# A change to a kernel

A Trainium2 kernel in raw Bass. Each change is traced through the code before it is run; then its result is given, and at the end why.

## The inputs

From the reference program:

~~~python
D_MODEL = 2048
BATCH = 1
SEQ = 256
DEPTH = 1
MEM_LEN = 256
GRID_W = 64
N_MIXERS = 4
GROUP_W = D_MODEL // N_MIXERS
ML_HEADS = 4
ML_DH = GROUP_W // ML_HEADS
ML_CHUNK = 64
ML_CONV = 3
HG_HEADS = 4
HG_DK = GROUP_W // HG_HEADS
HG_CHUNK = 16
FN_GROUPS = 4
FN_CH = GROUP_W // FN_GROUPS
NA_HEADS = 8
NA_DH = GROUP_W // NA_HEADS
NA_KH = 8
NA_KW = 16
XA_HEADS = 4
XA_DH = D_MODEL // XA_HEADS
MOE_GROUPS = 4
MOE_PER_GROUP = 8
MOE_EXPERTS = MOE_GROUPS * MOE_PER_GROUP
MOE_TOPK = 2
MOE_FF = D_MODEL // 4
MOE_BLOCK = 128
EPS = 1e-6
F32 = jnp.float32
IN_SIZES = (GROUP_W, GROUP_W, GROUP_W, GROUP_W, 4 * ML_HEADS,
            GROUP_W, GROUP_W, GROUP_W, GROUP_W, GROUP_W,
            GROUP_W,
            GROUP_W, GROUP_W, GROUP_W)
IN_W = 13 * GROUP_W + 4 * ML_HEADS
kernel_name = 'hybrid_parallel_heads_hmoe_encoder'
_drawn_inputs = setup_inputs
def setup_inputs(seed: int = 0) -> dict:
    key = jax.random.key(seed)
    ks = jax.random.split(key, 24)
    nrm = lambda k, shape, scale: jax.random.normal(k, shape, F32) * scale
    gain = lambda k, shape: 1.0 + 0.02 * jax.random.normal(k, shape, F32)
    gate_base = jnp.tile(jnp.concatenate([jnp.zeros((ML_HEADS,), F32), jnp.linspace(3.0, 6.0, ML_HEADS, dtype=F32)]), 2)
    dsc = D_MODEL ** -0.5
    return {
        'x': nrm(ks[0], (BATCH, SEQ, D_MODEL), 1.0),
        'mem': nrm(ks[1], (BATCH, MEM_LEN, D_MODEL), 1.0),
        'norm_mix': gain(ks[2], (DEPTH, D_MODEL)),
        'norm_cross': gain(ks[3], (DEPTH, D_MODEL)),
        'norm_ffn': gain(ks[4], (DEPTH, D_MODEL)),
        'norm_final': gain(ks[5], (D_MODEL,)),
        'norm_mem': gain(ks[6], (D_MODEL,)),
        'w_in': nrm(ks[7], (DEPTH, D_MODEL, IN_W), dsc),
        'mlstm_conv': nrm(ks[8], (DEPTH, ML_CONV, 2 * GROUP_W), ML_CONV ** -0.5),
        'mlstm_gate_bias': gate_base[None, :] + nrm(ks[9], (DEPTH, 4 * ML_HEADS), 0.1),
        'hgrn_lower_bound': nrm(ks[10], (DEPTH, GROUP_W), 0.1),
        'na_rpb': nrm(ks[11], (DEPTH, NA_HEADS, 2 * NA_KH - 1, 2 * NA_KW - 1), 0.05),
        'group_gain': gain(ks[12], (DEPTH, D_MODEL)),
        'w_out': nrm(ks[13], (DEPTH, D_MODEL, D_MODEL), dsc),
        'xa_wq': nrm(ks[14], (DEPTH, D_MODEL, D_MODEL), dsc),
        'xa_wk': nrm(ks[15], (DEPTH, D_MODEL, D_MODEL), dsc),
        'xa_wv': nrm(ks[16], (DEPTH, D_MODEL, D_MODEL), dsc),
        'xa_wo': nrm(ks[17], (DEPTH, D_MODEL, D_MODEL), dsc),
        'moe_router_group': nrm(ks[18], (DEPTH, D_MODEL, MOE_GROUPS), dsc),
        'moe_router_expert': nrm(ks[19], (DEPTH, D_MODEL, MOE_EXPERTS), dsc),
        'moe_w1': nrm(ks[20], (DEPTH, MOE_EXPERTS, D_MODEL, MOE_FF), dsc),
        'moe_w3': nrm(ks[21], (DEPTH, MOE_EXPERTS, D_MODEL, MOE_FF), dsc),
        'moe_w2': nrm(ks[22], (DEPTH, MOE_EXPERTS, MOE_FF, D_MODEL), MOE_FF ** -0.5),
    }
def setup_inputs(seed=0):
    import zlib
    import numpy as np
    out = dict(_drawn_inputs(seed))
    spreads = {}
    factors = {'norm_cross': 8.0, 'norm_final': 7.543, 'norm_mem': 8.0, 'na_rpb': 2.695, 'norm_ffn': 8.0}
    for name, (base, spread) in spreads.items():
        noise = np.random.default_rng([zlib.crc32(name.encode()), seed]).standard_normal(out[name].shape)
        drawn = base * np.exp(spread * noise) if base else spread * noise
        out[name] = jnp.asarray(drawn.astype(out[name].dtype))
    for name, factor in factors.items():
        out[name] = (out[name] * factor).astype(out[name].dtype)
    return out
~~~

## The kernel

This version passes the check below. Parts that the changes do not touch are left out, as marked.

~~~python
from contextlib import ExitStack
import numpy as np
import concourse.bass as bass
from concourse import mybir
ALU = mybir.AluOpType
ACT = mybir.ActivationFunctionType
AX = mybir.AxisListType
F32 = mybir.dt.float32
I32 = mybir.dt.int32
U32 = mybir.dt.uint32
U8 = mybir.dt.uint8
F32R = mybir.dt.float32r
P = 128
D = 2048
KT = D // P
T = 256
NT = T // P
GW = 512
NH = 4
CH = 4
# ... lines 21 to 23 left out
NE = 32
NG = 4
PG = NE // NG
# ... lines 27 to 32 stand in the diff
EPS = 1e-6
GRID_W = 64
NA_H = 8
NA_D = 64
# ... lines 37 to 40 left out
XA_D = D // XA_H
NEG = -1.0e30
LOWEST = -3.0e38
W_IN = [
    ("mq", True, 0, 1.0), ("mk", True, 512, 1.0), ("mv", False, 1024, 1.0), ("mo", False, 1536, 1.0),
    ("hq", True, 2064, 1.0), ("hff", True, 2576, 1.0), ("hfb", True, 3088, 1.0), ("hi", False, 3600, 1.0),
    ("hg", False, 4112, 1.0), ("fu", True, 4624, 1.0), ("nq", True, 5136, NA_D ** -0.5), ("nk", True, 5648, 1.0),
# ... lines 48 to 50 left out
G_IN = len(W_IN)
# ... lines 52 to 80 left out
    before = (c[:, None] < c[None, :]) * 1.0
# ... lines 82 to 117 left out
def load_order():
    order = []
# ... lines 120 to 148 left out
def program(nc, ins, out, dbg=None):
    dbg = dbg or {}
    with ExitStack() as ctx:
# ... lines 152 to 156 left out
        arena = Arena(sb("arena", [P, 202 * 256]))
        extra = Arena(sb("extra", [P, 16 * 256]))
# ... lines 159 to 165 left out
        st = sb("stats", [P, 64])
        hmask = sb("hmask", [P, 2 * (HG_LEVELS - 1) * P], U8).rearrange("p (d l t) -> p d l t", d=2, t=P)
        ps = ctx.enter_context(nc.psum_tensor("ps", [P, 8, 512], F32))
# ... lines 169 to 229 left out
        down_ev, pick = arena(101.5, 512), arena(200, T)
        fgain, sq_out = arena(56, D), arena(152, 1024)
        hn = arena(64, NT, D)
        hg = arena(120, NT, D)
        DONE = ((0, 0), (1, 0), (0, 1), (1, 1))
        sel = arena(103.5, NT, EB)
        xe = [arena(48, KT, EB), arena(50, KT, EB)]
        sg, hT = arena(201.5, ECH, EB), arena(201, ECH, EB)
# ... lines 238 to 241 left out
        before, ones = routec[:, 0:P], routec[:, P:2 * P]
# ... lines 243 to 263 left out
        slot_kib = [kib + 8 * k for kib in (202, 104, 120, 152, 184, 80, 16, 32, 136, 168) for k in range(0, 2, UNIT)]
        order = load_order()
        unit_of = {unit: at for at, unit in enumerate(order)}
# ... lines 267 to 273 stand in the diff
            first = i - i % UNIT
            return unit_of[(n, m, first)] % len(slot_kib) if isinstance(n, int) and n < NE else last_units[(m, first)]
        def piece(n, m, i, many=1):
# ... lines 277 to 282 stand in the diff
            if len(shape) == 2:
                return vv.rearrange("p (a b) -> p a b", b=shape[1])
            if len(shape) == 3:
                return vv.rearrange("p (a b c) -> p a b c", b=shape[1], c=shape[2])
            return vv
        S = {}
        for n in ["xt_in0", "xt_in1", "x0_in", "x_in", "mem_in", "mem_t_in", "front_in", "cmix_in", "cdft_in", "cmask_in", "wg_in",
                  "bias_in0", "bias_in1", "wr_in", "fgain_in", "out_done",
# ... lines 291 to 295 left out
                  "hp_act", "hp_dve", "h_sub", "h_exp", "h_mulq", "h_mulk", "h_pe", "h_cp", "h_o", "h_oev",
                  "na_s", "na_m", "na_max", "na_p", "na_r", "na_t", "na_tev", "na_o", "na_y", "y_done",
                  "xs_pe", "xs_max", "xs_p", "xs_diag", "xs_t", "xs_tev", "xs_o", "xs_oa", "xs_od",
# ... lines 299 to 305 stand in the diff
        block = ctx.enter_context(nc.Block())
        w_src = {G_WK: "xa_wk", G_WV: "xa_wv", G_WO: "w_out", G_WQ: "xa_wq", G_XO: "xa_wo"}
        g1, g3, g2 = ins["moe_w1"][0], ins["moe_w3"][0], ins["moe_w2"][0]
        def split_chunk(g, i):
            return g * NCH + i, w_hi[0 if g < G_WO else 1]
        def dense_chunk(g, i):
            if g < G_IN:
                w, c0 = ins["w_in"][0], W_IN[g][2]
            else:
                base = G_IN + 4 * ((g - G_IN) // 4)
                w, c0 = ins[w_src[base]][0], 512 * (g - base)
            return w[i * CH * P:(i + 1) * CH * P, c0:c0 + 512].rearrange("(c p) n -> p c n", p=P)
        def of_expert(w, e):
            return w[e] if isinstance(e, int) else w[bass.ds(e, 1)].rearrange("a k n -> (a k) n")
        def expert_rows(e, m, i, many):
            if m < 2:
                return of_expert((g1, g3)[m], e).rearrange("(p k) n -> p k n", k=KT)[:, ECH * i:ECH * (i + many), :]
            rows_ = of_expert(g2, e).rearrange("(p c) d -> p c d", c=ECH)
            return rows_[:, i:i + many, :] if many > 1 else rows_[:, i, :]
        @block.sync
        def _(sp):
# ... lines 327 to 355 left out
            used = ("up_used0", "up_used1", "dn_used")
            def load_unit(at):
                n, m, i = order[at]
                parts, many = (2, 1) if at in IN_PARTS else (1, UNIT)
                for k in range(parts):
                    if at >= len(slot_kib):
                        was_n, was_m, was_i = order[at - len(slot_kib)]
# ... lines 363 to 369 stand in the diff
            load_dense(G_WO)
            sp.wait_ge(S["chunk_used"], G_WO * NCH)
            sp.dma_start(h, ins["x"][0].rearrange("(j p) d -> p j d", p=P)).then_inc(S["x_in"], 16)
# ... lines 373 to 382 left out
            for m in range(2):
                load_dense(G_XO + 2 + m)
                for at in (2 * m + 1, 2 * m + 2):
                    load_unit(at)
# ... lines 387 to 389 left out
            sp.wait_ge(S["chunk_used"], (G_XO + 4) * NCH)
            for at in range(7, len(order)):
# ... lines 392 to 402 stand in the diff
                for j in range(NT):
                    sp.wait_ge(S["fin_dve"], k * NT + (j + 1))
                    sp.wait_ge(S["fin_act"], k * NT + (j + 1))
                    sp.dma_start(out[0, j * P:(j + 1) * P, :], hg[:, j, :]).then_inc(S["out_done"], 16)
# ... lines 407 to 416 left out
        def _(pool):
# ... lines 418 to 420 left out
            for s in range(2 * HG_LEVELS):
# ... lines 422 to 424 left out
                pool.wait_ge(S["h_exp"], s + 1)
                if s >= 1:
# ... lines 427 to 444 stand in the diff
            def turn(n, src, part=range(KT // 2)):
                for kk in part:
# ... lines 447 to 573 left out
            last_in = lambda i: dense_split(G_IN - 1, W_IN[-1][1], split[G_IN], part=[i])
# ... lines 575 to 607 left out
            for s in range(2 * HG_LEVELS):
# ... lines 609 to 617 left out
                for hd in range(NH):
                    if lev < HG_LEVELS - 2:
                        for u in range(NT):
                            for half in range(2):
                                own = slice(half * 64, half * 64 + 64)
                                t_ = qk[:, hd, u * P + half * 64:u * P + half * 64 + 64]
                                last = mm(bank(b0 + u, NH, P)[own, hd, own], t_, t_, start=True, stop=True)
                    elif lev < HG_LEVELS - 1:
                        for u in range(NT):
                            t_ = qk[:, hd, u * P:(u + 1) * P]
# ... lines 628 to 807 left out
            def gather(n):
# ... lines 809 to 813 left out
                else:
                    pe.wait_ge(S["pick_all"], n - 1 if isinstance(n, int) else n)
# ... lines 816 to 819 left out
            def rank_rows(n):
                if not isinstance(n, int):
                    pe.wait_ge(S["xe_dve"], n + 1)
                elif n + 1 < NE:
                    pe.wait_ge(S["xe_dve"], n + 2)
                else:
                    pe.wait_ge(S["pick_all"], n)
                for j in range(NT):
                    of = rank1[:, n, j:j + 1] if isinstance(n, int) else over_rank[:, j:j + 1]
                    last = mm(ps[:, 5, j * P:(j + 1) * P], of.to_broadcast([P, P]), ident, start=True, stop=True)
                last.then_inc(S["row_pe"], 1)
            def arrived(n, m, i):
                if isinstance(n, int) and n < NE:
                    return 16 * landed[unit_of[(n, m, i - i % UNIT)]]
                return (n + (1 - NE + loads[slot_of(n, m, i)])) * 16
            def up(n, m, i, par):
# ... lines 836 to 840 left out
                pe.wait_ge(s_slot[slot_of(n, m, i)], arrived(n, m, i))
                for c in range(ECH):
                    last = mm(ps[EB * c:EB * (c + 1), m, :], xe[par][:, ECH * i + c, :], piece(n, m, i)[:, c, :],
                              start=(i == 0), stop=(i == ECH - 1))
                last.then_inc(S["up_used0" if m == 0 else "up_used1"], 1)
            def sums(n):
                if not (isinstance(n, int) and n == 0):
                    pe.wait_ge(S["e_h"], n)
                for m in range(2):
                    pe.wait_ge(S["ev_g" if m == 0 else "ev_u"], n + 1)
                    for c in range(ECH):
                        for own in HALVES:
                            last = mm(bank(2 + m, ECH, EB)[own, c, :], up_ev[:, m, c * P + own.start:c * P + own.stop], stack,
                                      start=True, stop=True)
                    last.then_inc(S["sum_g" if m == 0 else "sum_u"], 1)
            def down(n, i):
# ... lines 857 to 867 stand in the diff
                last.then_inc(S["dn_used"], 1)
            def comb(n, q, b0=6, behind=0, at=None):
# ... lines 870 to 877 stand in the diff
                    last = mm(ps[:, b0 + b, :], pick[rows_, j * P:(j + 1) * P], down_ev[rows_, :], start=True, stop=True)
                last.then_inc(S["c_pe"], 1)
            def products(n):
                sums(n)
                rank_rows(n)
                for i in range(ECH):
                    down(n, i)
            def block_n(n, back, par, then=True, counts=False):
                if counts:
                    pe.wait_ge(S["r_dve"], 4)
                    mm(ps[:, 7, 0:2 * OVB], ones, flat(ov_rhs), start=True, stop=True).then_inc(S["r_pe"], 1)
                if back is not None:
                    products(back)
                    if then:
                        gather(n + 1)
                for i in range(ECH):
                    up(n, 0, i, par)
                if back is None and then:
                    gather(n + 1)
                for i in range(ECH):
                    up(n, 1, i, par)
                    if back is not None:
                        comb(back, i)
            def finish_n(n):
                products(n)
                for q in range(4):
                    comb(n, q, 6 - 6 * (q % 2), 1, DONE[q])
            gather(0)
# ... lines 906 to 917 stand in the diff
        @block.scalar
        def _(act):
            fn = nc.scalar.activation
            steps, calls = [0], [0]
            def step(ins_):
                steps[0] += 1
                ins_.then_inc(S["act_step"], 1)
                act.wait_ge(S["act_step"], steps[0])
            def sqrt_table():
                fn(st[:, 60:61], ident[:, 0:1], ACT.Sqrt)
            def exp_table():
                fn(st[:, 60:61], ident[:, 0:1], ACT.Exp)
            def squares(src, to):
                sqrt_table()
                step(fn(to, src[:, 0, :], ACT.Square, accum_out=st[:, 0:1]))
                fn(to, src[:, 1, :], ACT.Square, accum_out=st[:, 1:2]).then_inc(S["sq_act"], 1)
            def rsqrt(w):
                calls[0] += 1
                act.wait_ge(S["var_dve"], calls[0])
                fn(st[:, 16:16 + w], st[:, 8:8 + w], ACT.Sqrt).then_inc(S["rs_act"], 1)
# ... lines 938 to 956 left out
            def high(g, part):
                for i in part:
# ... lines 959 to 962 left out
                    for u in range(2):
                        fn(hi_ring[(2 * n + u) % 4][:], ring_a[i][:, 2 * u:2 * u + 2, :], ACT.Copy).then_inc(S["w_hi"], 1)
            def dense_out(g, dst, scale=1.0):
# ... lines 966 to 968 left out
                fn(dst, ps[:, 2 * (g % 2), :] if len(dst.shape) == 2 else bank(2 * (g % 2), NH, P), ACT.Copy, scale=scale).then_inc(S["proj_a"], 1)
# ... lines 970 to 1020 left out
            def memory_hi(part):
                for n in part:
                    act.wait_ge(S["m_gain"], n + 1)
                    fn(split["mem"][0][:, CH * n:CH * (n + 1), :], mem_t[:, CH * n:CH * (n + 1), :], ACT.Copy).then_inc(S["m_hi"], 1)
            gates_f = [flat(buf[name]) for name in ("hff", "hfb")]
            for g in range(G_IN + 1):
# ... lines 1027 to 1030 left out
                if g == G_ML - 1:
                    act.wait_ge(S["gate_dve"], 3)
                    fn(gr[:, 2:4, :], gr[:, 2:4, :], ACT.Exp, scale=-1.0).then_inc(S["gate_act"], 1)
# ... lines 1034 to 1051 left out
                if g == G_IN - 1:
                    memory_hi((2, 3))
                    act.wait_ge(S["fn_pe"], 1)
                    fn(fa[:, 0].rearrange("p g c n -> p (g c n)"), flat(ps[:, 4:6, :]), ACT.Copy).then_inc(S["fn_act"], 1)
                    high(g, (2,))
                    act.wait_ge(S["yv_mo"], 1)
                    for j in range(NT):
                        fn(ysq[:, j, :], yml[:, j, :], ACT.Square, accum_out=st[:, j:j + 1]).then_inc(S["yv_sq"], 1)
                    for w in range(2):
                        fn(flat(htmp[w]), gates_f[w], ACT.Abs).then_inc(S["hp_act"], 1)
                    for w in range(2):
                        act.wait_ge(S["hp_act"], w + 1)
                        fn(flat(htmp[w]), flat(htmp[w]), ACT.Exp, scale=-1.0).then_inc(S["hp_act"], 1)
# ... lines 1065 to 1070 left out
                    fn(yfn[:, 0, :], ps[:, 6, :], ACT.Copy).then_inc(S["fn_act"], 1)
# ... lines 1072 to 1074 left out
                    for j in range(NT):
                        fn(ysq[:, j, :], yfn[:, j, :], ACT.Square, accum_out=st[:, 2 + j:3 + j]).then_inc(S["yv_sq"], 1)
# ... lines 1077 to 1085 left out
            fn(st[:, 24:28], st[:, 16:20], ACT.Exp, scale=-0.5).then_inc(S["yv_exp"], 1)
# ... lines 1087 to 1098 left out
            fn(y[:, 0, GW:2 * GW], ps[:, 4, :], ACT.Copy).then_inc(S["h_oev"], 1)
            for m in range(NA_H // 2 * NT):
# ... lines 1101 to 1106 left out
                for u in range(2):
                    fn(npr[:, u, :], ns[:, u, :], ACT.Exp, bias=st[:, 52 + u:53 + u], accum_out=st[:, 54 + u:55 + u]).then_inc(S["na_p"], 1)
# ... lines 1109 to 1113 left out
                fn(npt.rearrange("p u s t -> p (u s t)"), ps[:, 5, :], ACT.Copy).then_inc(S["na_tev"], 1)
# ... lines 1115 to 1145 left out
            def xa_exp(hd):
# ... lines 1147 to 1149 left out
                for j in range(NT):
                    fn(xp[hd][:, j, :], bank(4 + hd, NT, T)[:, j, :], ACT.Exp, bias=st[:, 52 + j:53 + j], scale=st[:, 62 + j:63 + j],
                       accum_out=st[:, 54 + j:55 + j]).then_inc(S["xs_p"], 1)
            def xa_turned(hd):
                act.wait_ge(S["xs_t"], hd + 1)
                fn(flat(xpt[hd]), ps[:, 4 + hd, :], ACT.Copy).then_inc(S["xs_tev"], 1)
            def xa_out_hi(hd):
                b0 = 2 - 2 * (hd % 2)
                act.wait_ge(S["xs_o"], hd + 1)
                fn(split[G_XO][0][:, 4 * hd:4 * hd + 4, :].rearrange("p c t -> p (c t)"), flat(ps[:, b0:b0 + 2, :]), ACT.Copy).then_inc(S["xs_oa"], 1)
# ... lines 1160 to 1179 left out
            def part_square(n, j):
                fn(arena(200, 512), h[:, j, GW * n:GW * (n + 1)], ACT.Square, accum_out=st[:, 44 + 4 * j + n:45 + 4 * j + n]).then_inc(S["sq_part"], 1)
# ... lines 1182 to 1201 left out
            def root_of(j):
                calls[0] += 1
                act.wait_ge(S["var_dve"], calls[0])
                fn(st[:, 16 + j:17 + j], st[:, 8 + j:9 + j], ACT.Sqrt).then_inc(S["rs_act"], 1)
            def normalised(j):
                act.wait_ge(S["rms_dve"], 2 + j)
                fn(hn[:, j, :], h[:, j, :], ACT.Copy, scale=st[:, 40 + j:41 + j]).then_inc(S["hn_act"], 1)
# ... lines 1209 to 1223 left out
            for j in range(NT):
                step(fn(gexp, logit[:, j, 0:NG], ACT.Exp, bias=negm[:, j:j + 1], scale=st[:, 40 + j:41 + j], accum_out=gsum[:, j:j + 1]))
            act.wait_ge(S["r_dve"], 3)
            fn(vdif, vdif, ACT.Exp).then_inc(S["r_act"], 1)
            def up_out(n, m):
                act.wait_ge(S["up_used0" if m == 0 else "up_used1"], n * ECH + ECH)
                if not (isinstance(n, int) and n == 0):
                    act.wait_ge(S["sum_g" if m == 0 else "sum_u"], n)
                fn(up_ev[:, m, :].rearrange("p (c q) -> p c q", c=ECH), ps[:, m, :].rearrange("p (q c) -> p c q", c=ECH), ACT.Copy).then_inc(S["ev_g" if m == 0 else "ev_u"], 1)
            def silu(n):
                act.wait_ge(S["sum_g"], n + 1)
# ... lines 1235 to 1277 stand in the diff
            first_block(0)
# ... lines 1279 to 1285 stand in the diff
                with act.If(b < nov):
                    act.wait_ge(S["out_done"], 16 * NT)
                    first_block(b + NE)
                    finish_n(b + NE, b + 1)
                    act.wait_ge(S["out_done"], b * (16 * NT) + 32 * NT)
                    fn(st[:, 60:61], ident[:, 0:1], ACT.Copy)
        @block.vector
        def _(dve):
            V = nc.vector
            steps, calls, norms = [0], [0], [0]
            def step(ins_):
                steps[0] += 1
                ins_.then_inc(S["dve_step"], 1)
                dve.wait_ge(S["dve_step"], steps[0])
            def rsqrt(w, inv):
                calls[0] += 1
                ss, var, root, r, t_ = st[:, 0:w], st[:, 8:8 + w], st[:, 16:16 + w], st[:, 24:24 + w], st[:, 32:32 + w]
                V.tensor_scalar(var, ss, inv, EPS, ALU.mult, ALU.add).then_inc(S["var_dve"], 1)
# ... lines 1304 to 1341 left out
            def dense_out(g, dst, scale=1.0):
                dve.wait_ge(S["chunk_used"], NCH * (g + 1))
                src = ps[:, 2 * (g % 2) + 1, :] if len(dst.shape) == 2 else bank(2 * (g % 2) + 1, NH, P)
                (V.tensor_copy(dst, src) if isinstance(scale, float) and scale == 1.0 else V.tensor_scalar(dst, src, scale, None, ALU.mult)).then_inc(S["proj_b"], 1)
            def dense_add(g, n):
                dve.wait_ge(S["chunk_used"], NCH * (g + 1))
                for j in range(NT):
                    hv = h[:, j, GW * n:GW * (n + 1)]
                    V.tensor_tensor(hv, ps[:, 2 * (g % 2) + j, :], hv, ALU.add).then_inc(S["proj_a" if j == 0 else "proj_b"], 1)
            def w_in_out(g, name, fm, _, scale):
# ... lines 1352 to 1357 left out
                V.scalar_tensor_tensor(buf[name], got, scale, bc_mid(x_rms, NH), ALU.mult, ALU.mult).then_inc(S["proj_b"], 1)
# ... lines 1359 to 1454 left out
            def memory_rows(part):
                for n in part:
                    at = mem_t[:, CH * n:CH * (n + 1), :]
                    V.tensor_tensor(at, at, bc_mid(mem_rms, CH), ALU.mult).then_inc(S["m_rows"], 1)
            def memory_gains(part):
                for n in part:
                    at = mem_t[:, CH * n:CH * (n + 1), :]
                    dve.wait_ge(S["m_rows"], n + 1)
                    V.tensor_tensor(at, at, bc_last(cols[:, 3 * KT + CH * n:3 * KT + CH * (n + 1)], T), ALU.mult).then_inc(S["m_gain"], 1)
# ... lines 1464 to 1469 left out
            for g in range(G_IN + 1):
# ... lines 1471 to 1504 left out
                if g == G_IN - 1:
# ... lines 1506 to 1517 left out
                    V.tensor_scalar(st[:, 8:12], st[:, 0:4], 1.0 / GW, EPS, ALU.mult, ALU.add).then_inc(S["yv_dve"], 1)
# ... lines 1519 to 1576 left out
            def first_norms():
                var, r, t_ = st[:, 8:12], st[:, 24:28], st[:, 32:36]
# ... lines 1579 to 1609 left out
            def newton(w):
                calls[0] += 1
                dve.wait_ge(S["rs_act"], calls[0])
                var, root, r, t_ = st[:, 8:8 + w], st[:, 16:16 + w], st[:, 24:24 + w], st[:, 32:32 + w]
# ... lines 1614 to 1617 left out
            def head_squares():
# ... lines 1619 to 1622 left out
                V.tensor_scalar(st[:, 8:8 + NT * NH], st[:, 0:NT * NH], 1.0 / P, EPS, ALU.mult, ALU.add).then_inc(S["var_dve"], 1)
# ... lines 1624 to 1630 left out
                step(V.tensor_tensor(yh, yh, buf["hg"], ALU.mult))
            def group_squares(m):
# ... lines 1633 to 1636 left out
                V.tensor_scalar(st[:, 8:8 + NT], st[:, 0:NT], 1.0 / GW, EPS, ALU.mult, ALU.add).then_inc(S["var_dve"], 1)
# ... lines 1638 to 1643 left out
            for m in range(NA_H // 2 * NT):
# ... lines 1645 to 1664 left out
                V.reciprocal(st[:, 44:46], st[:, 54:56]).then_inc(S["na_r"], 1)
# ... lines 1666 to 1668 left out
                for u in range(2):
                    c0 = 3 * GW + (2 * i + u) * NA_D
                    V.tensor_scalar(y[:, j, c0:c0 + NA_D], bank(6, 2, NA_D)[:, u, :], st[:, 44 + u:45 + u], None, ALU.mult).then_inc(S["na_y"], 1)
# ... lines 1672 to 1746 left out
            def last_add(j):
                hv = h[:, j, 3 * GW:4 * GW]
                V.tensor_tensor(hv, ps[:, 2 * ((G_XO + 3) % 2) + j, :], hv, ALU.add).then_inc(S["proj_a" if j == 0 else "proj_b"], 1)
# ... lines 1750 to 1756 left out
            def variance_of(j):
                dve.wait_ge(S["sq_part"], 7 + j)
                step(V.tensor_reduce(st[:, j:j + 1], st[:, 44 + 4 * j:48 + 4 * j], AX.X, ALU.add))
                V.tensor_scalar(st[:, 8 + j:9 + j], st[:, j:j + 1], 1.0 / D, EPS, ALU.mult, ALU.add).then_inc(S["var_dve"], 1)
            def inverse_of(j):
                calls[0] += 1
                var, root, r, t_ = (st[:, c + j:c + j + 1] for c in (8, 16, 24, 32))
# ... lines 1764 to 1767 left out
                V.scalar_tensor_tensor(st[:, 40 + j:41 + j], t_, 1.5, r, ALU.add, ALU.mult).then_inc(S["rms_dve"], 1)
# ... lines 1769 to 1807 left out
            def chosen(n, ranks):
                if not (isinstance(n, int) and n == 0):
                    dve.wait_ge(S["g_pe"], n)
                V.tensor_tensor(sel, bc_mid(iota1, NT), bc_last(ranks, EB), ALU.is_equal).then_inc(S["sel_dve"], 1)
            def ranks_of(n):
                return rank1[:, n, :] if isinstance(n, int) else rank1[:, bass.ds(n, 1), :].rearrange("p a j -> p (a j)")
            def weight_of(n, j):
                return weight[:, n, j:j + 1] if isinstance(n, int) else weight[:, bass.ds(n, 1), j]
            def tokens(n, par):
                dve.wait_ge(S["g_pe"], n + 1)
                if not isinstance(n, int):
                    dve.wait_ge(S["up_used1"], n * ECH - ECH)
                elif n >= 2:
                    dve.wait_ge(S["up_used1"], (n - 1) * ECH)
                V.transpose(xe[par], ps[:, 5, :].rearrange("p (q k) -> p k q", k=KT)).then_inc(S["xt_dve"], 1)
                dve.wait_ge(S["xt_dve"], n + 1)
                V.tensor_tensor(xe[par], xe[par], bc_last(ffn_gain, EB), ALU.mult).then_inc(S["xe_dve"], 1)
# ... lines 1825 to 1845 left out
            step(V.tensor_scalar(blocks, count, float(EB), None, ALU.is_gt))
            for k in range(2, OVK + 1):
                step(V.tensor_scalar(rtmp, count, float(k * EB), None, ALU.is_gt))
# ... lines 1849 to 1851 left out
            step(V.tensor_reduce(eid, rtmp, AX.X, ALU.add))
# ... lines 1853 to 1856 left out
            step(V.tensor_reduce(first, rtmp, AX.X, ALU.add))
            step(V.tensor_tensor(first, iotap, first, ALU.subtract))
            step(V.tensor_scalar(first, first, float(EB), float(EB), ALU.mult, ALU.add))
# ... lines 1860 to 1880 stand in the diff
                picked(back)
                if then:
                    chosen(back + 2, ranks_of(back + 2))
                if then:
# ... lines 1885 to 1918 stand in the diff
            V.tensor_copy(table[0:1, 96:97], blk_in[0:1, NE - 1:NE])
            V.tensor_copy(over_first, ov[:, OVB:2 * OVB]).then_inc(S["tab_dve"], 1)
# ... lines 1921 to 1923 left out
            with dve.Fori(0, NE // 2 - 3) as e:
                block_n(e * 2 + 3, 1)
# ... lines 1926 to 1933 stand in the diff
                    n = b + NE
                    e = dve.value_load(table[0:1, bass.ds(b + 32, 1)], min_val=0, max_val=NE - 1)
# ... lines 1936 to 1939 left out
                    finish_n(n, e, b + 1)
# ... lines 1941 to 1962 left out
~~~

## The check

Each version is built for the chip and then run in the instruction-level simulator with its race detector on. The run must end, and the outputs must be finite and agree with the reference within bounds. A version can fail by a data race, a semaphore race, a deadlock, NaN or inf, wrong values, a read of memory that it has not written, or a refusal by the build. The simulator fills memory that was never written with NaN and refuses most reads of bytes that still belong to an earlier tile.

## Change 1, to the kernel above

~~~diff
--- before.py
+++ after.py
@@ -27,6 +27,7 @@
 ECH = 4
 UNIT = 2
 IN_PARTS = (10, 11)
+LAST = ((0, 512), (512, 512), (1024, 512), (1536, 256), (1792, 256))
 EB = 32
 OVK = -(-(T - EB) // EB)
 OVB = 2 * T // (EB + 1)
@@ -267,7 +268,7 @@
         loads = [0] * len(slot_kib)
         landed = []
         for at in range(len(order)):
-            loads[at % len(slot_kib)] += 2 if at in IN_PARTS else 1
+            loads[at % len(slot_kib)] += 2 if at in IN_PARTS else 0 if at >= len(order) - 2 else 1
             landed.append(loads[at % len(slot_kib)])
         last_units = {unit[1:]: unit_of[unit] % len(slot_kib) for unit in order if unit[0] == NE - 1}
         def slot_of(n, m, i):
@@ -277,6 +278,12 @@
             kib = slot_kib[slot_of(n, m, i)] + 8 * (i % UNIT)
             home, kib = (arena, kib) if kib < 202 else (extra, kib - 202)
             return home(kib, many * ECH, FF) if m < 2 else home(kib, many, D) if many > 1 else home(kib, D)
+        def last_weights(b):
+            w = LAST[b][1]
+            kib = slot_kib[(len(order) - 2 + (b > 1)) % len(slot_kib)] + (0, 8, 0, 8, 12)[b]
+            home, kib = (arena, kib) if kib < 202 else (extra, kib - 202)
+            return home(kib, ECH, w)
+        last_down = [down_ev, arena(156, 512)]
         def bank(b, *shape):
             w = int(np.prod(shape))
             vv = ps[:, b, 0:w]
@@ -299,7 +306,7 @@
                   "sq_part", "rms_dve", "hn_act", "sel_dve", "over_dve",
                   "xo_half", "r_pe", "r_dve", "r_act", "g_pe", "xt_dve", "row_pe", "tab_dve",
                   "xe_dve", "up_used0", "up_used1", "dn_used", "ev_g", "ev_u", "sum_g", "sum_u", "e_sg", "e_h",
-                  "ev_d", "pick_all", "c_pe", "c_add", "dn_last", "f_step", "f_sq", "f_var", "f_root", "f_inv", "f_gain", "fin_dve", "fin_act"]:
+                  "ev_d", "pick_all", "c_pe", "c_add", "last_in0", "last_in1", "last_in2", "last_in3", "last_in4", "last_dn", "last_d", "last_pe", "last_add", "last_sq", "f_step", "f_sq", "f_var", "f_root", "f_inv", "f_gain", "fin_dve", "fin_act"]:
             S[n] = sem(n)
         s_ring = [sem(f"ring_a{i}") for i in range(RING_A)]
         s_slot = [sem(f"slot{k}") for k in range(len(slot_kib))]
@@ -363,7 +370,8 @@
                         sp.wait_ge(S[used[was_m]], was_n * ECH + was_i + (k + 1 if parts == 2 else UNIT))
                     sp.dma_start(piece(n, m, i + k, many), expert_rows(n, m, i + k, many)).then_inc(s_slot[at % len(slot_kib)], 16)
             def load_over(e, n):
-                sp.wait_ge(S["dn_used"], n * ECH)
+                sp.wait_ge(S["dn_used"], n * ECH - ECH)
+                sp.wait_ge(S["last_dn"], len(LAST))
                 for m in range(3):
                     for i in range(0, ECH, UNIT):
                         sp.dma_start(piece(n, m, i, UNIT), expert_rows(e, m, i, UNIT)).then_inc(s_slot[slot_of(n, m, i)], 16)
@@ -392,11 +400,12 @@
                 if order[at] == (3, 0, 0):
                     sp.wait_ge(S["r_pe"], 1)
                     sp.dma_start(fgain, ins["norm_final"].rearrange("(a d) -> a d", a=1).to_broadcast([P, D])).then_inc(S["fgain_in"], 16)
-                if at == len(order) - 1:
+                if at >= len(order) - 2:
                     was_n, was_m, was_i = order[at - len(slot_kib)]
                     sp.wait_ge(S[used[was_m]], was_n * ECH + was_i + UNIT)
-                    sp.dma_start(piece(NE - 1, 2, 2), expert_rows(NE - 1, 2, 2, 1)).then_inc(S["dn_last"], 16)
-                    sp.dma_start(piece(NE - 1, 2, 3), expert_rows(NE - 1, 2, 3, 1)).then_inc(s_slot[at % len(slot_kib)], 16)
+                    for b in (0, 1) if at == len(order) - 2 else (2, 3, 4):
+                        c0, w = LAST[b]
+                        sp.dma_start(last_weights(b), of_expert(g2, NE - 1).rearrange("(p c) d -> p c d", c=ECH)[:, :, c0:c0 + w]).then_inc(S[f"last_in{b}"], 16)
                 else:
                     load_unit(at)
             def store(k):
@@ -427,18 +436,19 @@
                     pool.wait_ge(S["h_pe"], s)
                 nc.gpsimd.tensor_tensor(cut(hqk[s % 2]), cut(he[s % 2]), cut(buf["hff" if w == 0 else "hfb"]),
                                         ALU.mult).then_inc(S["h_mulk"], 1)
-            def gained(n):
-                for q in (0, 2):
-                    j = DONE[q][1]
-                    pool.wait_ge(S["c_add"], n * 4 + (q + 1))
-                    nc.gpsimd.tensor_tensor(hg[:, j, 0:1024], h[:, j, 0:1024], fgain[:, 0:1024], ALU.mult).then_inc(S["f_gain"], 1)
+            def gained(j):
+                nc.gpsimd.tensor_tensor(hg[:, j, 0:1024], h[:, j, 0:1024], fgain[:, 0:1024], ALU.mult).then_inc(S["f_gain"], 1)
             pool.wait_ge(S["fgain_in"], 16)
-            gained(NE - 1)
+            for j in range(NT):
+                pool.wait_ge(S["last_add"], NT + j + 1)
+                gained(j)
             pool.wait_ge(S["tab_dve"], 1)
             nov = pool.value_load(table[0:1, 96:97], min_val=0, max_val=OVB)
             with pool.Fori(0, OVB) as b:
                 with pool.If(b < nov):
-                    gained(b + NE)
+                    for q in (0, 2):
+                        pool.wait_ge(S["c_add"], b * 4 + (4 * (NE - 1) + q + 1))
+                        gained(DONE[q][1])
         @block.tensor
         def _(pe):
             mm = nc.tensor.matmul
@@ -857,11 +867,8 @@
                 if i == 0:
                     pe.wait_ge(S["e_h"], n + 1)
                     if not (isinstance(n, int) and n == 0):
-                        pe.wait_ge(S["ev_d"], n)
-                if isinstance(n, int) and n == NE - 1 and i == 2:
-                    pe.wait_ge(S["dn_last"], 16)
-                else:
-                    pe.wait_ge(s_slot[slot_of(n, 2, i)], arrived(n, 2, i))
+                        pe.wait_ge(S["ev_d"], n if isinstance(n, int) else n - 1)
+                pe.wait_ge(s_slot[slot_of(n, 2, i)], arrived(n, 2, i))
                 for b in range(4):
                     last = mm(ps[EB * b:EB * (b + 1), 4, :], hT[:, i, :], piece(n, 2, i)[:, b * 512:(b + 1) * 512],
                               start=(i == 0), stop=(i == ECH - 1))
@@ -870,8 +877,10 @@
                 u, j = (q // 2, q % 2) if at is None else at
                 if q == 0:
                     pe.wait_ge(S["pick_all"], n + 1)
-                    pe.wait_ge(S["ev_d"], n + 1)
-                if not (isinstance(n, int) and 4 * n + q <= behind):
+                    pe.wait_ge(S["ev_d"], n + 1 if isinstance(n, int) else n)
+                if not isinstance(n, int):
+                    pe.wait_ge(S["c_add"], n * 4 + (q - behind - 4))
+                elif 4 * n + q > behind:
                     pe.wait_ge(S["c_add"], n * 4 + (q - behind))
                 for b in range(2):
                     rows_ = slice(EB * (2 * u + b), EB * (2 * u + b + 1))
@@ -906,12 +915,44 @@
             block_n(0, None, 0)
             for n in range(1, NE):
                 block_n(n, n - 1, n % 2, then=(n < NE - 1), counts=(n == 1))
-            finish_n(NE - 1)
+            def last_products(b):
+                bank_, w = 4 + b % 2, LAST[b][1]
+                if b == 0:
+                    pe.wait_ge(S["e_h"], NE)
+                    pe.wait_ge(S["ev_d"], NE - 1)
+                elif b == 1:
+                    pe.wait_ge(S["pick_all"], NE)
+                else:
+                    pe.wait_ge(S["last_d"], b - 1)
+                pe.wait_ge(S[f"last_in{b}"], 16)
+                for i in range(ECH):
+                    last = mm(ps[EB * i:EB * (i + 1), bank_, 0:w], hT[:, i, :], last_weights(b)[:, i, :], start=True, stop=True)
+                last.then_inc(S["last_dn"], 1)
+            def last_comb(b, j):
+                w = LAST[b][1]
+                if j == 0:
+                    pe.wait_ge(S["last_d"], b + 1)
+                if b == 0:
+                    pe.wait_ge(S["pick_all"], NE)
+                    pe.wait_ge(S["c_add"], 4 * NE - 4)
+                elif b >= 2:
+                    pe.wait_ge(S["last_add"], NT * (b - 2) + j + 1)
+                mm(ps[:, 6 - 6 * (b % 2) + j, 0:w], pick[:, j * P:(j + 1) * P], last_down[b % 2][:, 0:w], start=True, stop=True).then_inc(S["last_pe"], 1)
+            sums(NE - 1)
+            rank_rows(NE - 1)
+            last_products(0)
+            for b in range(1, len(LAST)):
+                last_products(b)
+                for j in range(NT):
+                    last_comb(b - 1, j)
+            for j in range(NT):
+                last_comb(len(LAST) - 1, j)
             pe.wait_ge(S["tab_dve"], 1)
             nov = pe.value_load(table[0:1, 96:97], min_val=0, max_val=OVB)
             with pe.Fori(0, OVB) as b:
                 with pe.If(b < nov):
-                    pe.wait_ge(S["c_add"], b * 4 + 4 * NE)
+                    pe.wait_ge(S["c_add"], b * 4 + (4 * NE - 4))
+                    pe.wait_ge(S["last_add"], NT * len(LAST))
                     gather(b + NE)
                     block_n(b + NE, None, 0, then=False)
                     finish_n(b + NE)
@@ -1235,43 +1276,74 @@
                 if not (isinstance(n, int) and n == 0):
                     act.wait_ge(S["e_h"], n)
                 fn(flat(sg), flat(bank(2, ECH, EB)), ACT.Silu).then_inc(S["e_sg"], 1)
-            def down_out(n):
-                act.wait_ge(S["dn_used"], n * ECH + ECH)
-                if not (isinstance(n, int) and n == 0):
-                    act.wait_ge(S["c_pe"], n * 4)
+            def down_out():
                 fn(down_ev, ps[:, 4, :], ACT.Copy).then_inc(S["ev_d"], 1)
             def block_n(n, back):
                 if back is not None:
                     silu(back)
                 if back is not None:
-                    down_out(back)
+                    act.wait_ge(S["dn_used"], back * ECH + ECH)
+                    if not (isinstance(back, int) and back == 0):
+                        act.wait_ge(S["c_pe"], back * 4)
+                    down_out()
                 up_out(n, 0)
                 up_out(n, 1)
+            def root(j, k):
+                act.wait_ge(S["f_var"], k * NT + (j + 1))
+                fn(st[:, 16 + j:17 + j], st[:, 8 + j:9 + j], ACT.Sqrt).then_inc(S["f_root"], 1)
+            def scaled(j, k):
+                act.wait_ge(S["f_inv"], k * NT + (j + 1))
+                act.wait_ge(S["f_gain"], k * NT + (j + 1))
+                fn(hg[:, j, 0:1024], hg[:, j, 0:1024], ACT.Copy, scale=st[:, 24 + j:25 + j]).then_inc(S["fin_act"], 1)
+            def last_out(b):
+                w = LAST[b][1]
+                act.wait_ge(S["last_dn"], b + 1)
+                if b == 0:
+                    act.wait_ge(S["c_pe"], 4 * NE - 4)
+                elif b >= 2:
+                    act.wait_ge(S["last_pe"], NT * (b - 1))
+                fn(last_down[b % 2][:, 0:w], ps[:, 4 + b % 2, 0:w], ACT.Copy).then_inc(S["last_d"], 1)
+            def last_squares(b):
+                c0, w = LAST[b]
+                for j in range(NT):
+                    act.wait_ge(S["last_add"], NT * b + j + 1)
+                    if NT * b + j:
+                        act.wait_ge(S["last_sq"], NT * b + j)
+                    fn(sq_out[:, 0:w], h[:, j, c0:c0 + w], ACT.Square, accum_out=st[:, 44 + 5 * j + b:45 + 5 * j + b]).then_inc(S["last_sq"], 1)
+            def last_n():
+                silu(NE - 1)
+                sqrt_table()
+                last_out(0)
+                for b in range(1, len(LAST)):
+                    last_out(b)
+                    last_squares(b - 1)
+                last_squares(len(LAST) - 1)
+                for j in range(NT):
+                    root(j, 0)
+                    scaled(j, 0)
             def finish_n(n, k):
                 silu(n)
                 sqrt_table()
-                down_out(n)
+                act.wait_ge(S["dn_used"], n * ECH)
+                act.wait_ge(S["c_pe"], n * 4 - 4)
+                act.wait_ge(S["last_pe"], NT * len(LAST))
+                down_out()
                 def square(q):
                     u, j = DONE[q]
-                    act.wait_ge(S["c_add"], n * 4 + (q + 1))
-                    if not (isinstance(k, int) and q == 0):
-                        act.wait_ge(S["f_sq"], k * 4 + q)
+                    act.wait_ge(S["c_add"], n * 4 + (q - 3))
+                    if q == 0:
+                        act.wait_ge(S["f_root"], k * NT)
+                    else:
+                        act.wait_ge(S["f_sq"], k * 4 + (q - 4))
                     fn(sq_out, h[:, j, 1024 * u:1024 * (u + 1)], ACT.Square, accum_out=st[:, 44 + q:45 + q]).then_inc(S["f_sq"], 1)
-                def root(j):
-                    act.wait_ge(S["f_var"], k * NT + (j + 1))
-                    fn(st[:, 16 + j:17 + j], st[:, 8 + j:9 + j], ACT.Sqrt).then_inc(S["f_root"], 1)
-                def scaled(j):
-                    act.wait_ge(S["f_inv"], k * NT + (j + 1))
-                    act.wait_ge(S["f_gain"], k * NT + (j + 1))
-                    fn(hg[:, j, 0:1024], hg[:, j, 0:1024], ACT.Copy, scale=st[:, 24 + j:25 + j]).then_inc(S["fin_act"], 1)
                 square(0)
                 square(1)
-                root(0)
+                root(0, k)
                 square(2)
                 square(3)
-                scaled(0)
-                root(1)
-                scaled(1)
+                scaled(0, k)
+                root(1, k)
+                scaled(1, k)
             def first_block(n):
                 up_out(n, 0)
                 up_out(n, 1)
@@ -1279,7 +1351,7 @@
             block_n(1, 0)
             with act.Fori(2, NE) as e:
                 block_n(e, e - 1)
-            finish_n(NE - 1, 0)
+            last_n()
             act.wait_ge(S["tab_dve"], 1)
             nov = act.value_load(table[0:1, 96:97], min_val=0, max_val=OVB)
             with act.Fori(0, OVB) as b:
@@ -1860,21 +1932,23 @@
             for k, col_ in enumerate((eid, first)):
                 last = V.tensor_scalar(ov_rhs[:, k, :], ident[:, 0:OVB], col_, None, ALU.mult)
             last.then_inc(S["r_dve"], 1)
-            def gating(n):
+            def gating(n, past=False):
                 dve.wait_ge(S["e_sg"], n + 1)
                 dve.wait_ge(S["sum_u"], n + 1)
+                if past:
+                    dve.wait_ge(S["last_dn"], len(LAST))
                 if not (isinstance(n, int) and n == 0):
-                    dve.wait_ge(S["dn_used"], n * ECH)
+                    dve.wait_ge(S["dn_used"], n * ECH - ECH if past else n * ECH)
                 V.tensor_tensor(flat(hT), flat(bank(3, ECH, EB)), flat(sg), ALU.mult).then_inc(S["e_h"], 1)
-            def picked(n):
+            def picked(n, past=False):
                 dve.wait_ge(S["row_pe"], n + 1)
                 if not (isinstance(n, int) and n == 0):
-                    dve.wait_ge(S["c_pe"], n * 4)
+                    dve.wait_ge(S["c_add"], n * 4 - 4 if past else n * 4)
                 V.tensor_scalar(pick, ps[:, 5, 0:T], row1, None, ALU.is_equal).then_inc(S["pick_all"], 1)
             def add(n, e, q, b0=6, at=None):
                 u, j = (q // 2, q % 2) if at is None else at
                 hv = h[:, j, 1024 * u:1024 * (u + 1)]
-                dve.wait_ge(S["c_pe"], n * 4 + (q + 1))
+                dve.wait_ge(S["c_pe"], n * 4 + (q + 1 if at is None else q - 3))
                 V.scalar_tensor_tensor(hv, flat(ps[:, b0:b0 + 2, :]), weight_of(e, j), hv, ALU.mult, ALU.add).then_inc(S["c_add"], 1)
             def block_n(back, par, then=True):
                 gating(back)
@@ -1885,34 +1959,50 @@
                     tokens(back + 2, par)
                 for q in range(4):
                     add(back, back, q)
+            def inverse(j, k, step_f):
+                var, root, r, t_ = (st[:, c + j:c + j + 1] for c in (8, 16, 24, 32))
+                dve.wait_ge(S["f_root"], k * NT + (j + 1))
+                step_f(V.reciprocal(r, root))
+                step_f(V.tensor_tensor(t_, r, r, ALU.mult))
+                step_f(V.scalar_tensor_tensor(t_, t_, -0.5, var, ALU.mult, ALU.mult))
+                V.scalar_tensor_tensor(r, t_, 1.5, r, ALU.add, ALU.mult).then_inc(S["f_inv"], 1)
+                dve.wait_ge(S["f_inv"], k * NT + (j + 1))
+                V.scalar_tensor_tensor(hg[:, j, 1024:], h[:, j, 1024:], r, fgain[:, 1024:], ALU.mult, ALU.mult).then_inc(S["fin_dve"], 1)
+            def last_n():
+                gating(NE - 1)
+                picked(NE - 1)
+                for b, (c0, w) in enumerate(LAST):
+                    for j in range(NT):
+                        hv = h[:, j, c0:c0 + w]
+                        dve.wait_ge(S["last_pe"], NT * b + j + 1)
+                        V.scalar_tensor_tensor(hv, ps[:, 6 - 6 * (b % 2) + j, 0:w], weight_of(NE - 1, j), hv, ALU.mult, ALU.add).then_inc(S["last_add"], 1)
+                for j in range(NT):
+                    dve.wait_ge(S["last_sq"], NT * (len(LAST) - 1) + j + 1)
+                    step(V.tensor_reduce(st[:, j:j + 1], st[:, 44 + 5 * j:49 + 5 * j], AX.X, ALU.add))
+                    V.tensor_scalar(st[:, 8 + j:9 + j], st[:, j:j + 1], 1.0 / D, EPS, ALU.mult, ALU.add).then_inc(S["f_var"], 1)
+                    if j == 0:
+                        dve.wait_ge(S["fgain_in"], 16)
+                    inverse(j, 0, step)
             def finish_n(n, e, k):
-                gating(n)
-                picked(n)
+                gating(n, True)
+                dve.wait_ge(S["last_add"], NT * len(LAST))
+                picked(n, True)
                 def variance(j):
-                    dve.wait_ge(S["f_sq"], k * 4 + (2 * j + 2))
+                    dve.wait_ge(S["f_sq"], k * 4 + (2 * j - 2))
                     step_f(V.tensor_tensor(st[:, j:j + 1], st[:, 44 + 2 * j:45 + 2 * j], st[:, 45 + 2 * j:46 + 2 * j], ALU.add))
                     V.tensor_scalar(st[:, 8 + j:9 + j], st[:, j:j + 1], 1.0 / D, EPS, ALU.mult, ALU.add).then_inc(S["f_var"], 1)
-                def inverse(j):
-                    var, root, r, t_ = (st[:, c + j:c + j + 1] for c in (8, 16, 24, 32))
-                    dve.wait_ge(S["f_root"], k * NT + (j + 1))
-                    step_f(V.reciprocal(r, root))
-                    step_f(V.tensor_tensor(t_, r, r, ALU.mult))
-                    step_f(V.scalar_tensor_tensor(t_, t_, -0.5, var, ALU.mult, ALU.mult))
-                    V.scalar_tensor_tensor(r, t_, 1.5, r, ALU.add, ALU.mult).then_inc(S["f_inv"], 1)
-                    dve.wait_ge(S["f_inv"], k * NT + (j + 1))
-                    V.scalar_tensor_tensor(hg[:, j, 1024:], h[:, j, 1024:], r, fgain[:, 1024:], ALU.mult, ALU.mult).then_inc(S["fin_dve"], 1)
                 n_step = [0]
                 def step_f(ins_):
                     n_step[0] += 1
                     ins_.then_inc(S["f_step"], 1)
-                    dve.wait_ge(S["f_step"], k * (2 * 4) + n_step[0])
+                    dve.wait_ge(S["f_step"], k * (2 * 4) + (n_step[0] - 8))
                 for q in range(3):
                     add(n, e, q, 6 - 6 * (q % 2), DONE[q])
                 variance(0)
                 add(n, e, 3, 0, DONE[3])
-                inverse(0)
+                inverse(0, k, step_f)
                 variance(1)
-                inverse(1)
+                inverse(1, k, step_f)
             dve.wait_ge(S["r_pe"], 3)
             ov = ps[:, 7, 0:2 * OVB]
             V.tensor_copy(table[0:1, 32:32 + OVB], ov[0:1, 0:OVB])
@@ -1926,8 +2016,7 @@
                 block_n(e * 2 + 4, 0)
             block_n(NE - 3, 1)
             block_n(NE - 2, 0, False)
-            dve.wait_ge(S["fgain_in"], 16)
-            finish_n(NE - 1, NE - 1, 0)
+            last_n()
             nov = dve.value_load(table[0:1, 96:97], min_val=0, max_val=OVB)
             with dve.Fori(0, OVB) as b:
                 with dve.If(b < nov):
~~~

### Trace

1. Hunks, in order.
- `LAST`: five column pieces of the final expert's second matrix, widths 512, 512, 512, 256, 256.
- `loads`: the last two units no longer count on `s_slot`.
- `last_weights`, `last_down`: views of those two slots, plus a second 512-column buffer at arena 156.
- Semaphores: `last_in0..4`, `last_dn`, `last_d`, `last_pe`, `last_add`, `last_sq` come in; `dn_last` goes.
- SP: `load_over` waits change; the last two units load as five column pieces.
- Pool: `gained(j)` waits on `last_add` first, on shifted `c_add` in the loop.
- PE: `down` and `comb` offsets shift; `last_products` (banks 4, 5) and `last_comb` (banks 6, 7, 0, 1) replace `finish_n(NE - 1)`.
- ACT: `last_out`, `last_squares`, `last_n`; overflow offsets.
- DVE: `past` flags, `inverse` moved out, `last_n`; overflow offsets.

2. Arithmetic of the new tail. The old `down` accumulated over `i` into one quadrant per 512-column block. Now each `i` has its own quadrant, `ps[EB * i:EB * (i + 1), bank_, 0:w]`, with `start=True, stop=True`. The sum over `i` moves into `last_comb`, which contracts all 128 partitions of `pick` with `last_down`. Is `pick` valid on every quadrant? `picked` writes the whole tile, and the old `comb` used each 32-row slice as the selector for a different column block, so the four quadrants carry the same selection. The weight index also agrees: both `hT[:, i, :]` and the `"(p c) d -> p c d"` view use `i` as c. The four starts share a bank but sit in different quadrants; the Trainium skill's PSUM page puts the cleared zone at bank × quadrants written, so they do not disturb each other.

3. Slot bytes. `range(0, 2, UNIT)` yields only 0, so there are ten slots of 16 KiB. With 32 experts of six units, `order` has 192 entries, and units 190 and 191 take slots 0 (KiB 202, the extra tensor) and 1 (KiB 104). Pieces 0 and 1 are 4·512·4 = 8 KiB each, at 202 and 210, filling extra exactly. Piece 2 is 104–112, pieces 3 and 4 are 4 KiB each at 112 and 116, ending at 120 where `hg` begins. The body of `load_order` is left out; the removed branch shows unit 191 is `(NE - 1, 2, 2)`, and 190 as its other half is not printed.

4. Loads. For 190 and 191 the SP still waits `used[was_m]` for units 180 and 181, so the slots are free. Each piece has its own semaphore, and PE waits 16. `arrived` for the first overflow adds 1 to `loads`, which excludes the two units that no longer post on slots 0 and 1; the counts agree.

5. `last_down[1]` at 156–158 KiB lies in slot 3 (152–168). Could weights there still be in use? `last_out(1)` waits `last_dn` 2, posted by PE after every `up` and `down`; the tensor engine page says matmuls complete in program order. Unit 183, the slot's last load, was awaited by an earlier matmul. `sq_out` ends at 156, so there is no overlap. The reuse is ordered.

6. PSUM, first trip. Product 0 writes bank 4 after `e_h` 32 and `ev_d` 31, so ACT has read it for expert 30. Product 1 writes bank 5 after `pick_all` 32, so DVE has read the rank rows. Comb 0 writes banks 6 and 7 after `c_add` 124. Comb 1 writes banks 0 and 1, whose readers were `up_out(31)`; `sums(31)` has waited `ev_g` and `ev_u` 32.

7. Middle and last. Product 2 waits `last_d` 1, product 3 `last_d` 2, product 4 `last_d` 3: each is the evacuation two pieces back. `last_out(2)` waits `last_pe` 2, the two combs that read `last_down[0]`; `last_out(4)` waits 6, after comb 2. Comb 2 j=0 waits `last_add` 1; comb 4 j=1 waits `last_add` 6. All name the right predecessor.

8. Does the interleaving lock? PE order is P0 P1 C0 P2 C1 P3 C2 P4 C3 C4. ACT order is out0 out1 sq0 out2 sq1 out3 sq2 out4 sq3 sq4. sq0 needs `last_add` 2, from C0, which needs only out0. out2 needs P2, which needs out0. sq1 needs C1, needing out1. P3 follows C1. out4 needs P4, which waits out2 and follows C2. Every dependency points backwards.

9. Squares and norm. Columns are 44+5j+b, 44–53. `last_sq` 9 is piece 4 of row 0, 10 of row 1, and ACT serialises them with `NT * b + j`. `sq_out` is covered by the same wait. DVE then posts `f_var`, ACT `root`, DVE `inverse`. ACT `scaled(0, 0)` needs `f_gain` 1; Pool waits `last_add` 3 and 4, the second 512 columns of each row, so 0:1024 is complete. `root(1, 0)` follows without a cycle.

10. Removed waits in the final DVE tail: `fgain_in` survives inside `last_n` before `inverse`. `picked` waits `c_add` 4n instead of `c_pe`; each add follows its comb, so this is stronger, and DVE has already issued those adds.

11. Overflow, n=32. `dn_used` is 124, `c_pe` 124, `c_add` 124, `ev_d` 31. `load_over` waits 124 and `last_dn` 5. `down` waits `ev_d` 31; bank 4's last reader, out4, is covered since PE waited `last_add` 10. `comb` q=2 waits 128+2−5 = 125, the add of q=0, which shared bank 6. Adds wait `c_pe` 125 to 128; ACT evacuates at `dn_used` 128 and squares at `c_add` 125 to 128. At n=33 each rises by its block.

12. Overflow reuse. `gating` past waits `last_dn` 5 before overwriting `hT`; `picked` past follows `last_add` 10 before overwriting `pick`; ACT waits `last_pe` 10 before `down_ev`. `f_sq` starts at 0: q=1 waits 4k−3 = 1. q=0 waits `f_root` 2, which implies both reductions of columns 44–53 were done. `f_step` waits 8k+n−8, starting at 1. `variance` waits 2 and 4. Consistent.

13. Semaphore total grows by nine; the full list is partly left out, so the sum cannot be formed. The new operands are legal: the Pool multiply is SBUF only, and each matmul output fits one bank.

14. No fault is found. The riskiest access is the alternating reuse of banks and `last_down`, closed by `pe.wait_ge(S["last_d"], b - 1)` and `act.wait_ge(S["last_pe"], NT * (b - 1))`. The forecast is a pass, with the hidden load order and the unlisted semaphores as residual risk.

Verdict before the run: it passes the check (chance of passing: 87 in 100).

### Result

The version passed the check. It also gave the right result on a Trainium2 chip.

## Why change 1 passed

A near version deadlocked:

~~~text
DeadlockException: Deadlock detected!
simulate(): machine quiescent with 7 timeline(s) still parked — deadlock:
  Core 0: PE waits for DVE, DVE waits for PE.
  The program has branches, so an instruction said to be still to come may never run.
  Core 0: PE is stuck at I-7275 (EventSemaphore, just before kernel.py:873): e_h (Sem216) is 3 and must be >= 4. DVE I-13341 (TensorTensor, kernel.py:1943) would add 1, but comes 1 instruction after I-13746, where DVE is stuck; 5 more instructions would add to it.
[cut]
~~~

From that version to this one:

~~~diff
--- before.py
+++ after.py
@@ -1933,17 +1933,16 @@
                 last = V.tensor_scalar(ov_rhs[:, k, :], ident[:, 0:OVB], col_, None, ALU.mult)
             last.then_inc(S["r_dve"], 1)
-            def gating(n):
+            def gating(n, past=False):
                 dve.wait_ge(S["e_sg"], n + 1)
                 dve.wait_ge(S["sum_u"], n + 1)
-                if not isinstance(n, int):
+                if past:
                     dve.wait_ge(S["last_dn"], len(LAST))
-                    dve.wait_ge(S["dn_used"], n * ECH - ECH)
-                elif n >= 1:
-                    dve.wait_ge(S["dn_used"], n * ECH)
+                if not (isinstance(n, int) and n == 0):
+                    dve.wait_ge(S["dn_used"], n * ECH - ECH if past else n * ECH)
                 V.tensor_tensor(flat(hT), flat(bank(3, ECH, EB)), flat(sg), ALU.mult).then_inc(S["e_h"], 1)
-            def picked(n, past=None):
+            def picked(n, past=False):
                 dve.wait_ge(S["row_pe"], n + 1)
                 if not (isinstance(n, int) and n == 0):
-                    dve.wait_ge(S["c_add"], n * 4 if past is None else n * 4 - 4)
+                    dve.wait_ge(S["c_add"], n * 4 - 4 if past else n * 4)
                 V.tensor_scalar(pick, ps[:, 5, 0:T], row1, None, ALU.is_equal).then_inc(S["pick_all"], 1)
             def add(n, e, q, b0=6, at=None):
@@ -1986,7 +1985,7 @@
                     inverse(j, 0, step)
             def finish_n(n, e, k):
-                gating(n)
+                gating(n, True)
                 dve.wait_ge(S["last_add"], NT * len(LAST))
-                picked(n, NE)
+                picked(n, True)
                 def variance(j):
                     dve.wait_ge(S["f_sq"], k * 4 + (2 * j - 2))
~~~

The place that could most easily have broken is the choice of `gating`'s waits. `dve.wait_ge(S["last_dn"], len(LAST))` belongs only to the overflow, but the vector engine's main loop, `with dve.Fori(0, NE // 2 - 3) as e:`, also calls `block_n` with a symbolic index. The near version chose by `if not isinstance(n, int):`, so its first trip, `block_n(e * 2 + 3, 1)` with expert 3, took the overflow branch and waited for five `last_dn`. PE posts those only in `last_products`, after every ordinary block.

The message fits. `e_h` is 3 and must reach 4, which is `pe.wait_ge(S["e_h"], n + 1)` for n = 3, and the missing increment is the TensorTensor just past the point where DVE is stuck. The wait DVE sits on is in the cut part. It can only be `last_dn`: the message has DVE wait for PE, `sums(3)` posted `sum_u` 4 before PE reached this `down`, and the other wait in that branch, `dn_used` at 3·4 − 4 = 8, is already met by the 12 from experts 0 to 2.

This version decides by `if past:`, and of the printed calls only `finish_n`'s `gating(n, True)` sets the flag. The rule comes from the code: a symbolic index does not mean the overflow. PE's main loop is unrolled in Python, so its own `isinstance` choices are safe.

The trace in hindsight. The forecast was right, but the nearest danger was not tested. Step 12 checked `gating`'s `last_dn` wait only for the overflow, and no step asked whether the symbolic calls from the main `Fori` take it. Step 14 named bank and `last_down` reuse instead.

Step 8, "which needs only out0", is false: `last_comb(0, 0)` also waits for `pick_all` 32 and `c_add` 124. Its conclusion survives, since DVE posts both before it waits for any of the five pieces.

The other counts recompute as stated. Steps 3 and 13 leave the load order and the semaphore total to left-out lines; the pass settles both for this build.

To carry over. When a wait is added to a helper that is called both from a main dynamic loop and from a later overflow loop, check what selects it: a test for a symbolic index catches both callers, and the main loop then waits for increments that come only after it.
